# A change to a kernel

A Trainium2 kernel in raw Bass. Each change is traced through the code before it is run; then its result is given, and at the end why.

## The inputs

From the reference program:

~~~python
D_MODEL = 1024
BATCH = 1
SEQ = 512
DEPTH = 1
NSA_HEADS = 8
NSA_KV_HEADS = 2
NSA_GROUP = NSA_HEADS // NSA_KV_HEADS
HEAD_DIM = 64
CMP_BLOCK = 32
CMP_STRIDE = 16
CMP_HIDDEN = 256
SEL_BLOCK = 64
SEL_TOPK = 8
WINDOW = 256
WIN_QBLOCK = 128
FORCE_SCORE = 1.0e4
RET_HEADS = 4
RET_QK_DIM = 64
RET_V_DIM = 128
RET_CHUNK = 128
D_FF = 4 * D_MODEL
ROPE_THETA = 10000.0
EPS = 1e-6
NEG_INF = -1.0e30
NSA_Q_DIM = NSA_HEADS * HEAD_DIM
NSA_KV_DIM = NSA_KV_HEADS * HEAD_DIM
NSA_GATE_DIM = 3 * NSA_HEADS
RET_QK_WIDTH = RET_HEADS * RET_QK_DIM
RET_V_WIDTH = RET_HEADS * RET_V_DIM
MIX_WIDTH = NSA_Q_DIM + RET_V_WIDTH
IN_SIZES = [NSA_Q_DIM, NSA_KV_DIM, NSA_KV_DIM, NSA_KV_DIM, NSA_KV_DIM, NSA_KV_DIM, NSA_KV_DIM,
            NSA_GATE_DIM, RET_QK_WIDTH, RET_QK_WIDTH, RET_V_WIDTH, RET_V_WIDTH]
IN_WIDTH = sum(IN_SIZES)
MLSTM_HEADS = 4
MLSTM_WIDTH = D_MODEL
MLSTM_VDIM = MLSTM_WIDTH // MLSTM_HEADS
MLSTM_QKDIM = MLSTM_VDIM // 2
MLSTM_CONV = 4
MLSTM_CHUNK = 64
def setup_inputs(seed=0):
    out = dict(first_inputs(seed))
    for name, value in second_inputs(seed + 1).items():
        if name != "x":
            out[name + "_2"] = value
    return out
def setup_inputs(seed=0):
    import zlib
    import numpy as np
    out = dict(_drawn_inputs(seed))
    spreads = {}
    factors = {'q_norm_w': 8.0,
     'k_norm_w': 8.0,
     'cmp_pe_k': 30.894,
     'cmp_pe_v': 7.093,
     'ret_norm_w': 3.652}
    for name, (base, spread) in spreads.items():
        noise = np.random.default_rng([zlib.crc32(name.encode()), seed]).standard_normal(out[name].shape)
        drawn = base * np.exp(spread * noise) if base else spread * noise
        out[name] = __import__('jax').numpy.asarray(drawn.astype(out[name].dtype))
    for name, factor in factors.items():
        out[name] = (out[name] * factor).astype(out[name].dtype)
    return out
~~~

## The kernel

This version passes the check below. Parts that the changes do not touch are left out, as marked.

~~~python
import math
from contextlib import ExitStack
import numpy as np
import concourse.bass as bass
from concourse import mybir
F32 = mybir.dt.float32
F32R = mybir.dt.float32r
ALU = mybir.AluOpType
ACT = mybir.ActivationFunctionType
AX = mybir.AxisListType.X
P = 128
S = 512
NT = S // P
D = 1024
DC = D // P
TILE_BLOCKS = 16
TILE_COLS = TILE_BLOCKS * P
# ... lines 18 to 50 left out
CHUNKS = plan_chunks()
INDEX = {name: g for g, (name, _) in enumerate(CHUNKS)}
FIRST_BLOCK = np.concatenate([[0], np.cumsum([k for _, k in CHUNKS])]).tolist()
NTILES = FIRST_BLOCK[-1] // TILE_BLOCKS
assert FIRST_BLOCK[-1] % TILE_BLOCKS == 0
def last_tile(g):
    return (FIRST_BLOCK[g + 1] - 1) // TILE_BLOCKS
# ... lines 58 to 104 left out
def build(nc, d, out):
    ctx = ExitStack()
    with ctx:
        sems = {}
        def sem(name):
            if name not in sems:
                sems[name] = ctx.enter_context(nc.semaphore(name))
            return sems[name]
        base = [16512]
        def region(nbytes):
            at = base[0]
            base[0] += nbytes
            assert base[0] <= 229344, base[0]
# ... lines 118 to 123 left out
        RAW = 2
        raw = [new(f"raw{i}", [P, TILE_COLS]) for i in range(RAW)]
        whi = [new(f"whi{i}", [P, TILE_COLS], F32R) for i in range(2)]
        wlo = [new(f"wlo{i}", [P, TILE_COLS], F32R) for i in range(2)]
# ... lines 128 to 132 left out
        X = at("X", [P, NT, D], offX)
# ... lines 134 to 141 left out
        nmr = new("nmr", [P, NT])
        mv = new("mv", [P, NT, 2])
        sd = new("sd", [P, NT])
        dd = new("dd", [P, 8])
        AEC = new("AEC", [P, 2, NT, 4])
# ... lines 147 to 158 left out
        def rest(name, shape, dt=F32):
# ... lines 160 to 162 left out
            assert cur[0] <= 229344, (name, cur[0])
# ... lines 164 to 192 left out
        SUM = at("SUM", [P, 64], o + 13824)
        MX = at("MX", [P, 64], o + 14080)
        NM = at("NM", [P, 64], o + 14336)
# ... lines 196 to 227 left out
        assert cur[0] <= offJ + 12288
# ... lines 229 to 238 left out
        def iny(name, shape):
# ... lines 240 to 242 left out
            assert cur2[0] <= offY + 16384, name
# ... lines 244 to 252 left out
        GB = rest("GB", [P, 2, D])
# ... lines 254 to 261 left out
        def rd(t):
            return t.bitcast(F32)
# ... lines 264 to 285 left out
            def did(self, name):
                self.given[name] = self.given.get(name, 0) + 1
                return self.given[name]
            def due(self, name, k=1):
                self.waited[name] = self.waited.get(name, 0) + k
                return self.waited[name]
        @block.tensor
        def _(pe):
# ... lines 294 to 304 left out
            def gemm(name, hi, lo, before=None):
                g = INDEX[name]
                kn = CHUNKS[g][1]
                ps, where = bank("G")
                for k in range(kn):
                    b = FIRST_BLOCK[g] + k
                    t, c = b // TILE_BLOCKS, b % TILE_BLOCKS
                    if c == 0:
                        pe.wait_ge(sem("lo_split"), t + 1)
                    if before:
                        pe.wait_ge(sem(before), T.due(before))
                    wh, wl = (w[t % 2][:, c * P:(c + 1) * P] for w in (whi, wlo))
# ... lines 317 to 592 left out
        def _(act):
            A = Count()
            split = [0]
            def hi_upto(t):
                while split[0] <= min(t, NTILES - 1):
# ... lines 598 to 602 left out
                    act.activation(whi[n % 2][:], raw[n % RAW][:], ACT.Copy).then_inc(sem("hi_split"), 1)
                    split[0] += 1
            def take(name):
                hi_upto(last_tile(INDEX[name]) + 1)
                act.wait_ge(*full(name))
                return bank_of(name)
            def normed_out(s):
                act.wait_ge(sem("rstd_ready"), A.due("rstd_ready"))
                for i in (2, 3):
                    if s < 2:
                        act.activation(N[:, i, :], X[:, i, :], ACT.Copy, scale=sd[:, i:i + 1]).then_inc(sem("norm_rows_a"), 1)
                        act.wait_ge(sem("norm_rows_a"), A.did("norm_rows_a"))
                    else:
                        act.activation(N[:, i, :], X[:, i, :], ACT.Identity, scale=sd[:, i:i + 1],
                                              bias=nmr[:, i:i + 1]).then_inc(sem("norm_rows_a"), 1)
                        act.wait_ge(sem("norm_rows_a"), A.did("norm_rows_a"))
                hi_upto(last_tile(INDEX[["kc", "up0.0", "us0", "fv0.0"][s]]) + 1)
                if s == 2:
                    act.wait_ge(sem("mod_ready"), A.due("mod_ready"))
                for c in range(DC):
                    n = f"xT{s}.{c}"
                    act.wait_ge(*full(n))
                    ps = bank_of(n)
                    if c >= 2:
                        act.wait_ge(sem("A_ready"), [0, 8, 16, 32][s] + c - 1)
                    if s < 2:
                        ins = act.activation(Fb[c % 2][:], ps[:], ACT.Copy, scale=p_(["ln1", "ln2"][s], c))
                    else:
                        m = (s - 2) * 24
                        ins = act.activation(Fb[c % 2][:], ps[:], ACT.Identity, scale=mod[:, m + 8 + c:m + 9 + c],
                                             bias=mod[:, m + c:m + c + 1])
                    ins.then_inc(taken(n)[0], 1)
            def sqrt_sd():
# ... lines 636 to 641 stand in the diff
            sqrt_sd()
            normed_out(0)
            def a_post1(n, c):
                if n in NORMED:
                    act.wait_ge(*full(f"ssq_{n}"))
                    ps = bank_of(f"ssq_{n}")
                    if NORMED.index(n):
                        act.wait_ge(sem("rs_used"), A.due("rs_used"))
                    ins = act.activation(RS[:], ps[:], ACT.Sqrt, bias=eps["rms"])
                    ins.then_inc(taken(f"ssq_{n}")[0], 1)
                elif n in TURNED:
                    act.wait_ge(*full(f"turn_{n}"))
                    ps = bank_of(f"turn_{n}")
                    if n == "gate":
                        ins = act.activation(GT[:], ps[:, 0:96].rearrange("p (i c) -> p i c", i=NT), ACT.Copy)
                    elif n[0] == "v":
                        ins = act.activation(VT[:, "sw".index(n[1])], ps[:].rearrange("p (i c) -> p i c", i=NT),
                                             ACT.Copy)
                    else:
                        ins = act.activation(RV[:, :, int(n[2])], ps[:].rearrange("p (i c) -> p i c", i=NT),
                                             ACT.Copy)
                    ins.then_inc(taken(f"turn_{n}")[0], 1)
            for c, n in enumerate(WIN):
                ps = take(n)
                f = F4[c % 4]
                if c >= 4:
# ... lines 668 to 718 left out
            for i in range(NT + 1):
                if i < NT:
# ... lines 721 to 723 left out
                    act.activation(cP[i % 2][:], cS[i % 2][:], ACT.Exp, scale=DH ** -0.5).then_inc(sem("ce_ready"), 1)
# ... lines 725 to 729 left out
            def exps(u):
# ... lines 731 to 734 left out
                act.activation(Pr[u % 3][:, 0:n], sS[u % 3][:, 0:n], ACT.Exp, scale=DH ** -0.5,
                                      bias=NM[:, u:u + 1], accum_out=SUM[:, u:u + 1]).then_inc(sem("e_done"), 1)
# ... lines 737 to 750 left out
            for h in range(RET_H):
                act.wait_ge(sem("rvar_ready"), A.due("rvar_ready"))
                act.activation(sd[:], sd[:], ACT.Sqrt).then_inc(sem("sd_ready"), 1)
                act.wait_ge(sem("sd_ready"), A.did("sd_ready"))
            def back_out(name, buf, scale=1.0, wait=None):
# ... lines 756 to 758 left out
                act.activation(buf, ps[:], ACT.Copy, scale=scale).then_inc(taken(name)[0], 1)
            for n in range(DC):
                back_out(f"wout{n}", G4[n % 4][:], wait=f"wout{n - 4}T" if n >= 4 else None)
            sqrt_sd()
# ... lines 763 to 791 left out
            sqrt_sd()
            normed_out(2)
            for c in range(4):
                ps = take(f"us{c}")
                act.activation(U[:, c], ps[:], ACT.Identity, bias=p_("b_us", c)).then_inc(taken(f"us{c}")[0], 1)
            ps = take("if")
            act.activation(IF[:], ps[:], ACT.Identity, bias=p_("b_if")).then_inc(taken("if")[0], 1)
# ... lines 799 to 803 left out
            hi_upto(last_tile(INDEX[SPILLED[2]]))
            act.wait_ge(sem("bb_ready"), A.due("bb_ready"))
            act.wait_ge(*full("cT1"))
            for k, name in enumerate(SPILLED + [""]):
                if name:
# ... lines 809 to 812 left out
                    act.activation(stage[k % 3][:], ps[:], ACT.Identity if kind == "xm" else ACT.Sigmoid,
                                          bias=p_(f"b_{kind}", n)).then_inc(taken(name)[0], 1)
# ... lines 815 to 817 left out
                if k == 9:
                    act.wait_ge(sem("if_d"), A.due("if_d"))
                    act.activation(gr[0][32:36], gr[0][32:36], ACT.Exp, scale=-1.0).then_inc(sem("act_step"), 1)
                    act.wait_ge(sem("act_step"), A.did("act_step"))
                    act.activation(gr[0][32:36], gr[0][32:36], ACT.Ln, bias=1.0).then_inc(sem("if_a"), 1)
# ... lines 823 to 851 left out
            def head_decay(h):
                act.wait_ge(sem("nb_ready"), A.due("nb_ready"))
                nb = bank_of(f"nb{h}")
                for j in range(NT):
                    n = S - j * P
                    if n > P:
                        ins = act.activation(E[h % 2][:, TRI[j] + P:TRI[j] + n], nb[:, (j + 1) * P:S], ACT.Exp,
                                             bias=AEC[:, 0, j, h:h + 1])
                    if j == NT - 2:
                        ins.then_inc(taken(f"nb{h}")[0], 1)
                    act.activation(E[h % 2][:, TRI[j]:TRI[j] + P], NBd[:, j, :], ACT.Exp,
                                          bias=AEC[:, 0, j, h:h + 1]).then_inc(sem("e_ready"), 1)
                    act.wait_ge(sem("e_ready"), A.did("e_ready"))
            def head_qk(h):
                for x, n in enumerate((f"mq{h}", f"mk{h}")):
                    ps = take(n)
                    act.activation(QK[:, x], ps[:], ACT.Copy, scale=[ML_DK ** -0.5, 1.0][x]).then_inc(taken(n)[0], 1)
# ... lines 869 to 873 left out
            for h in range(ML_H):
# ... lines 875 to 879 left out
                    head_decay(h + 1)
                act.wait_ge(sem("rvar_ready"), A.due("rvar_ready"))
                act.activation(sd[:], sd[:], ACT.Sqrt).then_inc(sem("sd_ready"), 1)
                act.wait_ge(sem("sd_ready"), A.did("sd_ready"))
                act.wait_ge(sem("hf_ready"), A.due("hf_ready"))
                if h:
                    act.wait_ge(*full(f"hT{h - 1}.1"))
                for i in range(NT):
                    ps = bank_of(f"mn{h}.{i}")
                    act.activation(H[:, i, :], ps[:, 0:ML_DV], ACT.Identity, scale=sd[:, i:i + 1],
                                          bias=nmr[:, i:i + 1]).then_inc(taken(f"mn{h}.{i}")[0], 1)
                for c in range(2):
                    act.wait_ge(sem("hf_out"), A.due("hf_out"))
                    act.activation(Bhi[:, 2 * h + c], Fb[c][:], ACT.Copy).then_inc(sem("hf_hi"), 1)
                    act.wait_ge(sem("hf_hi"), A.did("hf_hi"))
                if h < ML_H - 2:
                    head_qk(h + 2)
            for n in range(DC):
                for x, nm, fn, bias in [(1, "gv", ACT.Copy, None), (2, "gg", ACT.Sigmoid, None),
                                        (0, "md", ACT.Copy, None)]:
                    ps = take(f"{nm}{n}")
                    if x == 1:
                        act.wait_ge(sem("g8_free"), A.due("g8_free"))
                    kw = {"bias": p_(bias, n)} if bias else {}
                    act.activation(G8[x][:], ps[:], fn, **kw).then_inc(taken(f"{nm}{n}")[0], 1)
            act.wait_ge(sem("g8_free"), A.due("g8_free"))
# ... lines 906 to 913 stand in the diff
                    ps = take(f"fv{g}.{j}")
                    if g or j:
                        act.wait_ge(sem("fb_done"), A.due("fb_done"))
                    act.activation(FV[:], ps[:], ACT.Copy).then_inc(taken(f"fv{g}.{j}")[0], 1)
                    ps = take(f"fg{g}.{j}")
                    act.activation(GP[:, 2:2 + S], ps[:], ACT.Copy).then_inc(taken(f"fg{g}.{j}")[0], 1)
                    act.wait_ge(sem("fc_ready"), A.due("fc_ready"))
                    act.activation(FG[:], FG[:], ACT.Gelu_apprx_tanh).then_inc(sem("fg_ready"), 1)
                    act.wait_ge(sem("fg_ready"), A.did("fg_ready"))
                for n in range(DC):
                    ps = take(f"fd{g}.{n}")
                    v = g * 8 + n
                    if v >= 2:
# ... lines 927 to 939 stand in the diff
            tt, ts, stt = dve.tensor_tensor, dve.tensor_scalar, dve.scalar_tensor_tensor
            def quarter_stats(q, tiles=range(NT)):
                for i in tiles:
                    dve.bn_stats(st4[:, i, q, :], X[:, i, q * 256:(q + 1) * 256]).then_inc(sem("dve_step"), 1)
                    dve.wait_ge(sem("dve_step"), v.did("dve_step"))
            def row_stats(rms):
                for i in range(NT - 1):
                    dve.bn_aggr(mv[:, i, :], st4[:, i].rearrange("p a b -> p (a b)"))
                dve.bn_aggr(mv[:, NT - 1, :], st4[:, NT - 1].rearrange("p a b -> p (a b)")).then_inc(sem("dve_step"), 1)
                dve.wait_ge(sem("dve_step"), v.did("dve_step"))
                if rms:
                    tt(sd[:], mv[:, :, 0], mv[:, :, 0], ALU.mult).then_inc(sem("dve_step"), 1)
                    dve.wait_ge(sem("dve_step"), v.did("dve_step"))
                    tt(sd[:], sd[:], mv[:, :, 1], ALU.add).then_inc(sem("dve_step"), 1)
                    dve.wait_ge(sem("dve_step"), v.did("dve_step"))
                    ts(sd[:], sd[:], RMS_EPS, None, ALU.add).then_inc(sem("var_ready"), 1)
                    dve.wait_ge(sem("var_ready"), v.did("var_ready"))
                else:
                    ts(sd[:], mv[:, :, 1], LN_EPS, None, ALU.add).then_inc(sem("var_ready"), 1)
                    dve.wait_ge(sem("var_ready"), v.did("var_ready"))
                dve.wait_ge(sem("sd_ready"), v.due("sd_ready"))
                dve.reciprocal(sd[:], sd[:]).then_inc(sem("dve_step"), 1)
                dve.wait_ge(sem("dve_step"), v.did("dve_step"))
            def norm_rows(s):
                rms = s < 2
                row_stats(rms)
                if rms:
                    dve.sem_inc(sem("rstd_ready"), 1)
                else:
                    stt(nmr[:], mv[:, :, 0], -1.0, sd[:], ALU.mult, ALU.mult).then_inc(sem("rstd_ready"), 1)
                    dve.wait_ge(sem("rstd_ready"), v.did("rstd_ready"))
                for i in range(2):
                    if rms:
                        ins = ts(N[:, i, :], X[:, i, :], sd[:, i:i + 1], None, ALU.mult)
                    else:
                        ins = ts(N[:, i, :], X[:, i, :], mv[:, i, 0:1], sd[:, i:i + 1], ALU.subtract, ALU.mult)
# ... lines 976 to 978 left out
            def split_to(hi, lo, f, name):
                dve.tensor_copy(hi, f).then_inc(sem("dve_step"), 1)
                dve.wait_ge(sem("dve_step"), v.did("dve_step"))
                tt(lo, f, rd(hi), ALU.subtract).then_inc(sem(name), 1)
                dve.wait_ge(sem(name), v.did(name))
            def normed_in(s):
                for c in range(DC):
                    pool_, b, k = product[f"xT{s}.{c}"]
                    dve.wait_ge(sem(f"free_{pool_}{b}"), k)
                    dve.tensor_copy(Ahi[:, c], Fb[c % 2][:]).then_inc(sem("dve_step"), 1)
                    dve.wait_ge(sem("dve_step"), v.did("dve_step"))
                    tt(Alo[:, c], Fb[c % 2][:], rd(Ahi[:, c]), ALU.subtract).then_inc(sem("A_ready"), 1)
# ... lines 991 to 1009 left out
                tt(o, f[:], rope[:, 0], ALU.mult).then_inc(sem("dve_step"), 1)
                dve.wait_ge(sem("dve_step"), v.did("dve_step"))
# ... lines 1012 to 1015 left out
            for c, n in enumerate(WIN + ["", ""]):
                if 1 <= c <= len(WIN) and WIN[c - 1] in NORMED:
                    m = WIN[c - 1]
                    dve.wait_ge(*taken(f"ssq_{m}"))
                    dve.reciprocal(RS[:], RS[:]).then_inc(sem("dve_step"), 1)
                    dve.wait_ge(sem("dve_step"), v.did("dve_step"))
                    w = p_("qn") if m[0] == "q" else p_("kn", ["kc", "ks", "kw"].index(m))
                    f = F4[(c - 1) % 4]
                    stt(f[:], f[:], w, RS[:], ALU.mult, ALU.mult).then_inc(sem("rope_in"), 1)
# ... lines 1025 to 1038 left out
                        ts(kcp[w][:, lp], view[:, 2 * l, :, half:half + NCMP], p_(pe_, lp), None, ALU.add).then_inc(sem("dve_step"), 1)
                        dve.wait_ge(sem("dve_step"), v.did("dve_step"))
# ... lines 1041 to 1048 left out
            dve.memset(HVr[:], 0.0).then_inc(sem("dve_step"), 1)
            dve.wait_ge(sem("dve_step"), v.did("dve_step"))
# ... lines 1051 to 1054 left out
                                           HK[1][:, hc, g, :].unsqueeze(1).to_broadcast([P, REP, NCMP])).then_inc(sem("dve_step"), 1)
                    dve.wait_ge(sem("dve_step"), v.did("dve_step"))
# ... lines 1057 to 1059 left out
            def cmp_scores(i):
# ... lines 1061 to 1068 left out
                dve.tensor_reduce(m8[0][:], c[:], AX, ALU.max).then_inc(sem("dve_step"), 1)
                dve.wait_ge(sem("dve_step"), v.did("dve_step"))
                tt(c[:], c[:], m8[0][:].unsqueeze(2).to_broadcast([P, HEADS, NCMP_PAD]), ALU.subtract).then_inc(sem("cs_ready"), 1)
# ... lines 1072 to 1076 left out
                dve.tensor_reduce(m8[1][:], c[:], AX, ALU.add).then_inc(sem("dve_step"), 1)
                dve.wait_ge(sem("dve_step"), v.did("dve_step"))
                dve.reciprocal(m8[2][:], m8[1][:]).then_inc(sem("dve_step"), 1)
                dve.wait_ge(sem("dve_step"), v.did("dve_step"))
                tt(m8[3][:], m8[2][:], GT[:, i, 0:8], ALU.mult)
                tt(c[:], c[:], m1, ALU.mult).then_inc(sem("dve_step"), 1)
                dve.wait_ge(sem("dve_step"), v.did("dve_step"))
# ... lines 1084 to 1107 left out
                dve.reciprocal(MX[:, u:u + 1], SUM[:, u:u + 1]).then_inc(sem("dve_step"), 1)
                dve.wait_ge(sem("dve_step"), v.did("dve_step"))
# ... lines 1110 to 1113 left out
            def mixed(i):
# ... lines 1115 to 1118 left out
                dve.tensor_copy(Bhi[:, 0:4, cols], o4).then_inc(sem("dve_step"), 1)
                dve.wait_ge(sem("dve_step"), v.did("dve_step"))
                tt(Blo[:, 0:4, cols], o4, rd(Bhi[:, 0:4, cols]), ALU.subtract).then_inc(taken(f"o{i}")[0], 1)
# ... lines 1122 to 1141 left out
            def group_norm(h):
# ... lines 1143 to 1145 left out
                    dve.bn_stats(st4[:, i, 0, :], ps[:, i * P:(i + 1) * P]).then_inc(sem("dve_step"), 1)
                    dve.wait_ge(sem("dve_step"), v.did("dve_step"))
                for i in range(NT):
                    dve.bn_aggr(mv[:, i, :], st4[:, i, 0, :]).then_inc(sem("dve_step"), 1)
                    dve.wait_ge(sem("dve_step"), v.did("dve_step"))
                ts(sd[:], mv[:, :, 1], RMS_EPS, None, ALU.add).then_inc(sem("rvar_ready"), 1)
                dve.wait_ge(sem("rvar_ready"), v.did("rvar_ready"))
                dve.wait_ge(sem("sd_ready"), v.due("sd_ready"))
                dve.reciprocal(sd[:], sd[:]).then_inc(sem("dve_step"), 1)
                dve.wait_ge(sem("dve_step"), v.did("dve_step"))
                if h:
                    dve.wait_ge(*full(f"mixT{3 + h}"))
                for i in range(NT):
                    ins = ts(YN[:, i, :], ps[:, i * P:(i + 1) * P], mv[:, i, 0:1], sd[:, i:i + 1],
                             ALU.subtract, ALU.mult)
# ... lines 1161 to 1164 left out
            def retention_out(h):
                dve.wait_ge(*full(f"mixT{4 + h}"))
                ps = bank_of(f"mixT{4 + h}")
                stt(Fb[0][:], ps[:], p_("retn", h), RG[:, h], ALU.mult, ALU.mult).then_inc(taken(f"mixT{4 + h}")[0], 1)
# ... lines 1169 to 1178 left out
            def back_in(name, n, alpha=None):
                dve.wait_ge(*full(f"{name}T"))
                ps = bank_of(f"{name}T")
                x = X[:, :, n * P:(n + 1) * P]
# ... lines 1183 to 1185 left out
                else:
                    ins = stt(x, x, alpha, t, ALU.mult, ALU.add)
# ... lines 1188 to 1211 left out
            def s5_angles():
                dve.wait_ge(sem("s5_a"), v.due("s5_a"))
                tt(c16(1), lre, c16(0), ALU.mult).then_inc(sem("dve_step"), 1)
                dve.wait_ge(sem("dve_step"), v.did("dve_step"))
                tt(c16(2), lim, c16(0), ALU.mult).then_inc(sem("s5_d"), 1)
                dve.wait_ge(sem("s5_d"), v.did("s5_d"))
                ts(c16(8), c16(2), 1.0 / (2 * math.pi), ROUND, ALU.mult, ALU.add).then_inc(sem("dve_step"), 1)
                dve.wait_ge(sem("dve_step"), v.did("dve_step"))
                ts(c16(8), c16(8), ROUND, None, ALU.subtract).then_inc(sem("dve_step"), 1)
                dve.wait_ge(sem("dve_step"), v.did("dve_step"))
                c1 = 6.28125
                c2 = round((2 * math.pi - c1) * 2.0 ** 20) / 2.0 ** 20
                c3 = 2 * math.pi - c1 - c2
                for k in (c1, c2, c3):
                    stt(c16(2), c16(8), -k, c16(2), ALU.mult, ALU.add).then_inc(sem("dve_step"), 1)
                    dve.wait_ge(sem("dve_step"), v.did("dve_step"))
                ts(c16(5), c16(2), math.pi - 1e-6, -math.pi + 1e-6, ALU.min, ALU.max).then_inc(sem("dve_step"), 1)
                dve.wait_ge(sem("dve_step"), v.did("dve_step"))
                stt(c16(6), c16(5), -1.0, c16(5), ALU.mult, ALU.max).then_inc(sem("dve_step"), 1)
                dve.wait_ge(sem("dve_step"), v.did("dve_step"))
                ts(c16(6), c16(6), -1.0, math.pi / 2, ALU.mult, ALU.add).then_inc(sem("s5_d"), 1)
                dve.wait_ge(sem("s5_d"), v.did("s5_d"))
            def s5_factors():
                dve.wait_ge(sem("s5_a"), v.due("s5_a", 3))
                tt(ar1, mag, co, ALU.mult).then_inc(sem("dve_step"), 1)
                dve.wait_ge(sem("dve_step"), v.did("dve_step"))
                ts(ar1, ar1, 1.0, None, ALU.subtract).then_inc(sem("dve_step"), 1)
                dve.wait_ge(sem("dve_step"), v.did("dve_step"))
                tt(ai, mag, si, ALU.mult).then_inc(sem("dve_step"), 1)
                dve.wait_ge(sem("dve_step"), v.did("dve_step"))
                tt(den, lre, lre, ALU.mult).then_inc(sem("dve_step"), 1)
                dve.wait_ge(sem("dve_step"), v.did("dve_step"))
                tt(t1, lim, lim, ALU.mult).then_inc(sem("dve_step"), 1)
                dve.wait_ge(sem("dve_step"), v.did("dve_step"))
                tt(den, den, t1, ALU.add).then_inc(sem("dve_step"), 1)
                dve.wait_ge(sem("dve_step"), v.did("dve_step"))
                dve.reciprocal(den, den).then_inc(sem("dve_step"), 1)
                dve.wait_ge(sem("dve_step"), v.did("dve_step"))
                for z, (a, b_, op) in ((zr, (ar1, ai, ALU.add)), (zi, (ai, ar1, ALU.subtract))):
                    tt(t1, a, lre, ALU.mult).then_inc(sem("dve_step"), 1)
                    dve.wait_ge(sem("dve_step"), v.did("dve_step"))
                    tt(t2, b_, lim, ALU.mult).then_inc(sem("dve_step"), 1)
                    dve.wait_ge(sem("dve_step"), v.did("dve_step"))
                    tt(z, t1, t2, op).then_inc(sem("dve_step"), 1)
                    dve.wait_ge(sem("dve_step"), v.did("dve_step"))
                    tt(z, z, den, ALU.mult).then_inc(sem("dve_step"), 1)
                    dve.wait_ge(sem("dve_step"), v.did("dve_step"))
                dve.tensor_copy(pw[:, 0, 0], co).then_inc(sem("dve_step"), 1)
                dve.wait_ge(sem("dve_step"), v.did("dve_step"))
                dve.tensor_copy(pw[:, 0, 1], si).then_inc(sem("dve_step"), 1)
                dve.wait_ge(sem("dve_step"), v.did("dve_step"))
                for m in range(8):
                    tt(t1, pw[:, m, 0], pw[:, m, 0], ALU.mult).then_inc(sem("dve_step"), 1)
                    dve.wait_ge(sem("dve_step"), v.did("dve_step"))
                    tt(t2, pw[:, m, 1], pw[:, m, 1], ALU.mult).then_inc(sem("dve_step"), 1)
                    dve.wait_ge(sem("dve_step"), v.did("dve_step"))
                    tt(pw[:, m + 1, 0], t1, t2, ALU.subtract).then_inc(sem("dve_step"), 1)
                    dve.wait_ge(sem("dve_step"), v.did("dve_step"))
                    tt(t1, pw[:, m, 0], pw[:, m, 1], ALU.mult).then_inc(sem("dve_step"), 1)
# ... lines 1271 to 1287 left out
                tt(sg[:, 0, :, 3], t1, t2, ALU.subtract).then_inc(sem("dve_step"), 1)
# ... lines 1289 to 1298 left out
            def s5_inputs():
# ... lines 1300 to 1308 left out
                tt(bri[0][:], bri[0][:], b0, ALU.subtract).then_inc(sem("dve_step"), 1)
# ... lines 1310 to 1314 left out
            def s5_double(e, k0, k1):
# ... lines 1316 to 1327 left out
                tt(c_new, c_new, a, ALU.subtract).then_inc(sem("dve_step"), 1)
# ... lines 1329 to 1345 left out
            for g, kg in enumerate(FF1_GROUPS):
                for j in range(kg):
# ... lines 1348 to 1353 left out
                    tt(Blo[:, j], r[:], rd(Bhi[:, j]), ALU.subtract).then_inc(sem("B_ready"), 1)
# ... lines 1355 to 1414 left out
            def conv(h):
# ... lines 1416 to 1420 left out
                for t in range(1, 4):
                    for c in range(2):
                        stt(CA[:, c], XM[h % 2][:, c, t:t + S], p_("cw", 4 * (k + c) + t), CA[:, c],
# ... lines 1424 to 1428 left out
            def gate_rows(part):
                f_, i_ = IF[32:36, :], IF[0:4, :]
                if part == 1:
                    dve.wait_ge(*taken("if"))
                    stt(gr[0][32:36, :], f_, -1.0, f_, ALU.mult, ALU.max).then_inc(sem("if_d"), 1)
# ... lines 1434 to 1437 left out
                    dve.wait_ge(sem("dve_step"), v.did("dve_step"))
                elif part == 2:
                    dve.wait_ge(sem("if_a"), v.due("if_a"))
                    tt(gr[1][32:36, :], gr[1][32:36, :], gr[0][32:36, :], ALU.subtract).then_inc(sem("dve_step"), 1)
                    dve.wait_ge(sem("dve_step"), v.did("dve_step"))
                    dve.tensor_tensor_scan(f_, dd[32:36, 2:3].to_broadcast([4, S]), gr[1][32:36, :],
                                                  0.0, ALU.mult, ALU.add).then_inc(sem("if_d"), 1)
                    dve.wait_ge(sem("if_d"), v.did("if_d"))
                else:
                    dve.wait_ge(sem("if_a"), v.due("if_a"))
                    tt(gr[1][0:4, :], i_, gr[0][0:4, :], ALU.subtract).then_inc(sem("dve_step"), 1)
                    dve.wait_ge(sem("dve_step"), v.did("dve_step"))
                    dve.tensor_tensor_scan(i_, gr[1][0:4, :], gr[1][0:4, :], 0.0, ALU.max, ALU.max).then_inc(sem("dve_step"), 1)
                    dve.wait_ge(sem("dve_step"), v.did("dve_step"))
                    stt(gr[0][0:4, :], gr[0][0:4, :], -1.0, i_, ALU.mult, ALU.subtract).then_inc(sem("if_d"), 1)
                    dve.wait_ge(sem("if_d"), v.did("if_d"))
                    ts(i_, i_, -1.0, None, ALU.mult).then_inc(sem("negM_ready"), 1)
                    dve.wait_ge(sem("negM_ready"), v.did("negM_ready"))
            def s5_out(cc):
                dve.wait_ge(*full(f"s5y{cc}"))
                ps = bank_of(f"s5y{cc}")
                stt(U[:, cc], U[:, cc], p_("s5d", cc), ps[:], ALU.mult, ALU.add).then_inc(taken(f"s5y{cc}")[0], 1)
                dve.wait_ge(*taken(f"s5y{cc}"))
                dve.sem_inc(sem("s5f_ready"), 1)
            for k in range(S5_CHUNKS):
                cc, m = divmod(k, 4)
# ... lines 1464 to 1476 stand in the diff
                br, bi = bank_of(f"bu0.{k}"), bank_of(f"bu1.{k}")
                tt(zr_[:], br[:], C[:], ALU.mult)
                tt(ta[:], bi[:], SN[:], ALU.mult)
                tt(zi_[:], bi[:], C[:], ALU.mult).then_inc(taken(f"bu1.{k}")[0], 1)
                dve.wait_ge(*taken(f"bu1.{k}"))
                tt(tb[:], br[:], SN[:], ALU.mult).then_inc(taken(f"bu0.{k}")[0], 1)
                dve.wait_ge(*taken(f"bu0.{k}"))
                tt(zr_[:], zr_[:], ta[:], ALU.add)
                tt(zi_[:], zi_[:], tb[:], ALU.subtract).then_inc(sem("dve_step"), 1)
                dve.wait_ge(sem("dve_step"), v.did("dve_step"))
                decay_ = mag[:, k:k + 1].to_broadcast([P, S])
                dve.tensor_tensor_scan(ta[:], decay_, zr_[:], 0.0, ALU.mult, ALU.add)
                dve.tensor_tensor_scan(tb[:], decay_, zi_[:], 0.0, ALU.mult, ALU.add).then_inc(sem("dve_step"), 1)
                dve.wait_ge(sem("dve_step"), v.did("dve_step"))
                if k:
                    if k % 4 == 0:
                        dve.wait_ge(*full(f"s5y{cc - 1}"))
                    else:
                        dve.wait_ge(sem("xs_used"), v.due("xs_used"))
                tt(xx[0][:], ta[:], C[:], ALU.mult)
                tt(zr_[:], tb[:], SN[:], ALU.mult)
                tt(xx[1][:], ta[:], SN[:], ALU.mult)
                tt(zi_[:], tb[:], C[:], ALU.mult).then_inc(sem("dve_step"), 1)
                dve.wait_ge(sem("dve_step"), v.did("dve_step"))
                tt(xx[0][:], xx[0][:], zr_[:], ALU.subtract)
                tt(xx[1][:], xx[1][:], zi_[:], ALU.add).then_inc(sem("xs_ready"), 1)
# ... lines 1503 to 1522 left out
            def conv_out(h):
                for c in range(2):
# ... lines 1525 to 1529 left out
                    tt(XCl[:, c], CA[:, c], rd(XCh[:, c]), ALU.subtract).then_inc(sem("xc_ready"), 1)
# ... lines 1531 to 1547 left out
            def values_out(h):
# ... lines 1549 to 1559 left out
                for i in range(NT - 1):
                    dve.bn_aggr(mv[:, i, :], st4[:, i, 0, :])
                dve.bn_aggr(mv[:, NT - 1, :], st4[:, NT - 1, 0, :]).then_inc(sem("dve_step"), 1)
                dve.wait_ge(sem("dve_step"), v.did("dve_step"))
                tt(sd[:], mv[:, :, 1], dd[:, 4:8], ALU.mult).then_inc(sem("dve_step"), 1)
                dve.wait_ge(sem("dve_step"), v.did("dve_step"))
                tt(sd[:], sd[:], dd[:, 4:8], ALU.mult).then_inc(sem("dve_step"), 1)
                dve.wait_ge(sem("dve_step"), v.did("dve_step"))
                ts(sd[:], sd[:], LN_EPS, None, ALU.add).then_inc(sem("rvar_ready"), 1)
                dve.wait_ge(sem("rvar_ready"), v.did("rvar_ready"))
                dve.wait_ge(sem("sd_ready"), v.due("sd_ready"))
                dve.reciprocal(sd[:], sd[:]).then_inc(sem("dve_step"), 1)
                dve.wait_ge(sem("dve_step"), v.did("dve_step"))
                tt(sd[:], sd[:], dd[:, 4:8], ALU.mult).then_inc(sem("dve_step"), 1)
                dve.wait_ge(sem("dve_step"), v.did("dve_step"))
                stt(nmr[:], mv[:, :, 0], -1.0, sd[:], ALU.mult, ALU.mult).then_inc(sem("hf_ready"), 1)
                dve.wait_ge(sem("hf_ready"), v.did("hf_ready"))
            def head_out(h):
                dve.wait_ge(sem(f"so_in{h % 2}"), v.due(f"so_in{h % 2}", 32))
                for c in range(2):
# ... lines 1580 to 1582 left out
                    stt(Fb[c][:], ps[:], p_("mg", k), SO[:, h % 2, c], ALU.mult, ALU.mult).then_inc(taken(f"hT{h}.{c}")[0], 1)
# ... lines 1584 to 1586 left out
            def head_low(h):
                for c in range(2):
                    k = 2 * h + c
                    dve.wait_ge(sem("hf_hi"), v.due("hf_hi"))
                    tt(Blo[:, k], Fb[c][:], rd(Bhi[:, k]), ALU.subtract).then_inc(sem("B_ready"), 1)
# ... lines 1592 to 1600 left out
                if h < ML_H - 2:
                    conv(h + 2)
                if h < ML_H - 1:
                    diagonal(h + 1)
                values_out(h)
                if h < ML_H - 2:
                    conv_out(h + 2)
                head_out(h)
            head_low(ML_H - 1)
            dve.sem_inc(sem("heads_done"), 1)
            dve.sem_inc(sem("g8_free"), 1)
            for n in range(DC):
                dve.wait_ge(*taken(f"md{n}"))
                dve.wait_ge(sem(f"gates_in{n % 3}"), 32 * (n // 3 + 1))
                tt(Y[:, n], G8[0][:], gates[:, n % 3, 0], ALU.mult).then_inc(sem("dve_step"), 1)
                dve.wait_ge(sem("dve_step"), v.did("dve_step"))
                tt(G8[1][:], G8[1][:], G8[2][:], ALU.mult).then_inc(sem("dve_step"), 1)
                dve.wait_ge(sem("dve_step"), v.did("dve_step"))
                tt(G8[1][:], G8[1][:], gates[:, n % 3, 1], ALU.mult).then_inc(sem("dve_step"), 1)
                dve.wait_ge(sem("dve_step"), v.did("dve_step"))
                tt(Y[:, n], Y[:, n], G8[1][:], ALU.add).then_inc(sem("dve_step"), 1)
                dve.wait_ge(sem("dve_step"), v.did("dve_step"))
                dve.sem_inc(sem("g8_free"), 1)
                split_to(Ahi[:, n], Alo[:, n], Y[:, n], "A_ready")
            for n in range(DC):
# ... lines 1626 to 1637 stand in the diff
            for q in range(4):
                quarter_stats(q)
            norm_rows(3)
            normed_in(3)
            dve.memset(GP[:, 0:2], 0.0).then_inc(sem("dve_step"), 1)
            dve.wait_ge(sem("dve_step"), v.did("dve_step"))
            for g, kg in enumerate(FF2_GROUPS):
                for j in range(kg):
                    k = g * 8 + j
                    dve.wait_ge(*taken(f"fg{g}.{j}"))
                    ts(FG[:], GP[:, 0:S], p_("fcw", 3 * k), p_("fcb", k), ALU.mult, ALU.add).then_inc(sem("dve_step"), 1)
                    dve.wait_ge(sem("dve_step"), v.did("dve_step"))
                    stt(FG[:], GP[:, 1:1 + S], p_("fcw", 3 * k + 1), FG[:], ALU.mult, ALU.add).then_inc(sem("dve_step"), 1)
                    dve.wait_ge(sem("dve_step"), v.did("dve_step"))
                    stt(FG[:], GP[:, 2:2 + S], p_("fcw", 3 * k + 2), FG[:], ALU.mult, ALU.add).then_inc(sem("fc_ready"), 1)
                    dve.wait_ge(sem("fc_ready"), v.did("fc_ready"))
                    dve.wait_ge(sem("fg_ready"), v.due("fg_ready"))
                    tt(FG[:], FG[:], FV[:], ALU.mult).then_inc(sem("dve_step"), 1)
                    dve.wait_ge(sem("dve_step"), v.did("dve_step"))
                    split_to(Bhi[:, j], Blo[:, j], FG[:], "B_ready")
                    dve.sem_inc(sem("fb_done"), 1)
                for n in range(DC):
                    dve.wait_ge(*taken(f"fd{g}.{n}"))
                    f = G8[(g * 8 + n) % 2]
                    if g == 0:
# ... lines 1663 to 1673 left out
        def _(sp):
            L = Count()
            def tiles(a, b):
                pairs = (b - a) // 2
                if a >= RAW and pairs > 2:
                    with sp.Fori(0, pairs) as pair:
                        for x in range(2):
                            slot = (a + x) % RAW
                            sp.wait_ge(sem("lo_split"), pair * 2 + (a + x - RAW + 1))
                            sp.dma_start(raw[slot][:], d["ws"][bass.ds(pair * 2 + (a + x), 1)]
                                         .rearrange("o p n -> (o p) n")).then_inc(sem(f"raw_in{slot}"), 16)
                    a += 2 * pairs
                for t in range(a, b):
                    if t >= RAW:
                        sp.wait_ge(sem("lo_split"), t - RAW + 1)
                    sp.dma_start(raw[t % RAW][:], d["ws"][t]).then_inc(sem(f"raw_in{t % RAW}"), 16)
            def at_chunk(name):
                return FIRST_BLOCK[INDEX[name]] // TILE_BLOCKS
            xv = d["x"].rearrange("(i p) n -> i p n", p=P)
            for i in range(NT):
                sp.dma_start(X[:, i, :], xv[i]).then_inc(sem(f"x_in{i}"), 16)
# ... lines 1695 to 1701 left out
            n_win = last_tile(INDEX[WIN[-1]]) + 2
# ... lines 1703 to 1710 left out
            for i in range(NT):
                sp.dma_start(X[:, i, :], xv[i]).then_inc(sem("x_again"), 16)
            n_out = last_tile(INDEX["wout7"]) + 2
# ... lines 1714 to 1727 left out
            n_ff1 = last_tile(INDEX["dn3.7"]) + 2
            tiles(n_out + 24, n_ff1)
            n_s5 = last_tile(INDEX[SPILLED[-1]]) + 2
# ... lines 1731 to 1748 left out
            tiles(n_s5, n_s5 + 1)
            for h in range(2, ML_H):
                sp.wait_ge(sem("conv_done"), L.due("conv_done"))
                sp.wait_ge(*taken(f"v{h - 2}.1"))
                load_xm(h)
            for h in range(2, ML_H):
                sp.wait_ge(sem("so_used"), L.due("so_used"))
                load_so(h)
                tiles(n_s5 + h - 1, n_s5 + h)
            n_heads = n_s5 + 3
            sp.wait_ge(sem("heads_done"), L.due("heads_done"))
            for x, nm in enumerate(("ln1g", "ln1b")):
                sp.dma_start(GB[:, x], d[nm].partition_broadcast(P)).then_inc(sem("gb_in"), 16)
            n_mix = last_tile(INDEX["mix7"]) + 2
            for n in range(DC):
                if n >= 3:
                    sp.wait_ge(sem("g8_free"), n - 1)
                for x, nm in enumerate(("ga", "gb")):
                    sp.dma_start(gates[:, n % 3, x], spill[SPILLED.index(f"{nm}{n}")])\
                      .then_inc(sem(f"gates_in{n % 3}"), 16)
                tiles(n_heads + n, n_heads + n + 1)
            tiles(n_heads + DC, n_mix)
            sp.wait_ge(sem("gb_used"), L.due("gb_used"))
            for x, nm in enumerate(("ln2g", "ln2b")):
                sp.dma_start(GB[:, x], d[nm].partition_broadcast(P)).then_inc(sem("gb_in"), 16)
# ... lines 1774 to 1780 stand in the diff
    sizes = [512] + [128] * 6 + [24, 256, 256, 512, 512]
    off = np.concatenate([[0], np.cumsum(sizes)])
    part = {n: w["w_in"][:, off[i]:off[i + 1]] for i, n in enumerate(
        ["q", "kc", "vc", "ks", "vs", "kw", "vw", "gate", "rq", "rk", "rv", "rg"])}
    w2 = w["w_in_2"]
    part2 = {"xm": w2[:, 0:1024], "om": w2[:, 1024:2048], "us": w2[:, 2056:2568], "ga": w2[:, 2568:3592],
             "gb": w2[:, 3592:4616]}
    def cols(a, n):
        return a[:, n * P:(n + 1) * P]
    def of(name):
        head, _, rest_ = name.partition(".")
        if name in ("kc", "vc", "ks", "kw", "vs", "vw"):
            return part[name]
        if name[0] == "q":
            r = int(name[1])
            q = part["q"].reshape(D, GROUPS, REP, DH)[:, :, r]
            return q.reshape(D, P)
        if name == "gate":
            return np.concatenate([part["gate"], np.zeros((D, P - 24), np.float32)], 1)
        if name[:2] in ("rq", "rk", "rv", "rg"):
            return cols(part[name[:2]], int(name[2]))
        if name[:4] == "wout":
            return cols(w["w_out"], int(name[4]))
        if name[:2] == "up":
            return cols(w["w_up"], 8 * int(head[2:]) + int(rest_))
# ... lines 1806 to 1833 left out
    for name, kn in CHUNKS:
        a = of(name)
        assert a.shape == (kn * P, P), (name, a.shape)
        blocks.append(a.reshape(kn, P, P))
    b = np.concatenate(blocks, 0).reshape(NTILES, TILE_BLOCKS, P, P)
    return np.ascontiguousarray(b.transpose(0, 2, 1, 3).reshape(NTILES, P, TILE_COLS))
def lay_out(inputs):
# ... lines 1841 to 1863 left out
    assert par.shape == (P, NPAR)
# ... lines 1865 to 1892 left out
~~~

## The check

Each version is built for the chip and then run in the instruction-level simulator with its race detector on. The run must end, and the outputs must be finite and agree with the reference within bounds. A version can fail by a data race, a semaphore race, a deadlock, NaN or inf, wrong values, a read of memory that it has not written, or a refusal by the build. The simulator fills memory that was never written with NaN and refuses most reads of bytes that still belong to an earlier tile.

## Change 1, to the kernel above

~~~diff
--- before.py
+++ after.py
@@ -636,6 +636,11 @@
                 act.wait_ge(sem("var_ready"), A.due("var_ready"))
                 act.activation(sd[:], sd[:], ACT.Sqrt).then_inc(sem("sd_ready"), 1)
                 act.wait_ge(sem("sd_ready"), A.did("sd_ready"))
+            def norm_last_tile():
+                act.wait_ge(sem("ln_ready"), A.due("ln_ready"))
+                act.activation(X[:, NT - 1, :], X[:, NT - 1, :], ACT.Identity, scale=sd[:, NT - 1:NT],
+                                      bias=nmr[:, NT - 1:NT]).then_inc(sem("ln_scaled"), 1)
+                act.wait_ge(sem("ln_scaled"), A.did("ln_scaled"))
             act.wait_ge(sem("con_in"), A.due("con_in", 16))
             act.wait_ge(sem("par_in"), A.due("par_in", 16))
             hi_upto(0)
@@ -906,8 +911,9 @@
             for n in range(DC):
                 back_out(f"mix{n}", G8[n % 2][:], scale=mod[:, 16 + n:17 + n],
                          wait=f"mix{n - 2}T" if n >= 2 else None)
-            for i in range(2):
-                sqrt_sd()
+            sqrt_sd()
+            norm_last_tile()
+            sqrt_sd()
             normed_out(3)
             for g, kg in enumerate(FF2_GROUPS):
                 for j in range(kg):
@@ -927,13 +933,28 @@
                         act.wait_ge(sem("fd_used"), v - 1)
                     act.activation(G8[v % 2][:], ps[:], ACT.Copy, scale=mod[:, 40 + n:41 + n]).then_inc(taken(f"fd{g}.{n}")[0], 1)
             sqrt_sd()
+            norm_last_tile()
         @block.gpsimd
         def _(pool):
-            with pool.Fori(0, NTILES // 2) as pair:
-                for slot in range(2):
-                    pool.wait_ge(sem("hi_split"), pair * 2 + (slot + 1))
-                    pool.tensor_tensor(wlo[slot][:], raw[slot][:], rd(whi[slot][:]), ALU.subtract)\
-                        .then_inc(sem("lo_split"), 1)
+            def low_parts(a, b):
+                with pool.Fori(0, (b - a) // 2) as pair:
+                    for slot in range(2):
+                        pool.wait_ge(sem("hi_split"), pair * 2 + (a + slot + 1))
+                        pool.tensor_tensor(wlo[slot][:], raw[slot][:], rd(whi[slot][:]), ALU.subtract)\
+                            .then_inc(sem("lo_split"), 1)
+            def gain_and_bias(k):
+                x = X[:, NT - 1, :]
+                pool.wait_ge(sem("ln_scaled"), k)
+                pool.wait_ge(sem("gb_in"), 32 * k)
+                pool.tensor_tensor(x, x, GB[:, 0], ALU.mult).then_inc(sem("pool_step"), 1)
+                pool.wait_ge(sem("pool_step"), k)
+                pool.tensor_tensor(x, x, GB[:, 1], ALU.add).then_inc(sem("ln_tile"), 1)
+            n_mix = last_tile(INDEX["mix7"]) + 2
+            assert n_mix % 2 == 0 and NTILES % 2 == 0
+            low_parts(0, n_mix)
+            gain_and_bias(1)
+            low_parts(n_mix, NTILES)
+            gain_and_bias(2)
         @block.vector
         def _(dve):
             v = Count()
@@ -1464,13 +1485,13 @@
                 C4, S4, a4, b4 = (t[:].rearrange("p (s t) -> p s t", s=4) for t in (C, SN, ta, tb))
                 gc, gs = (seg[:, x, k, :].unsqueeze(2).to_broadcast([P, 4, P]) for x in range(2))
                 c1, s1 = (ring_step[x][:, k, :].unsqueeze(1).to_broadcast([P, 4, P]) for x in range(2))
-                tt(a4, gs, s1, ALU.mult)
+                tt(a4[:, 1:4], gs[:, 1:4], s1[:, 1:4], ALU.mult)
                 tt(C4, gc, c1, ALU.mult)
-                tt(b4, gs, c1, ALU.mult)
+                tt(b4[:, 1:4], gs[:, 1:4], c1[:, 1:4], ALU.mult)
                 tt(S4, gc, s1, ALU.mult).then_inc(sem("dve_step"), 1)
                 dve.wait_ge(sem("dve_step"), v.did("dve_step"))
-                tt(C4, C4, a4, ALU.subtract)
-                tt(S4, S4, b4, ALU.add).then_inc(sem("dve_step"), 1)
+                tt(C4[:, 1:4], C4[:, 1:4], a4[:, 1:4], ALU.subtract)
+                tt(S4[:, 1:4], S4[:, 1:4], b4[:, 1:4], ALU.add).then_inc(sem("dve_step"), 1)
                 dve.wait_ge(sem("dve_step"), v.did("dve_step"))
                 dve.wait_ge(*full(f"bu0.{k}"))
                 dve.wait_ge(*full(f"bu1.{k}"))
@@ -1626,12 +1647,15 @@
                 back_in(f"mix{n}", n, ALPHA)
             def layer_norm(x):
                 row_stats(False)
+                stt(nmr[:], mv[:, :, 0], -1.0, sd[:], ALU.mult, ALU.mult).then_inc(sem("ln_ready"), 1)
+                dve.wait_ge(sem("ln_ready"), v.did("ln_ready"))
                 dve.wait_ge(sem("gb_in"), v.due("gb_in", 32))
-                for i in range(NT):
+                for i in range(NT - 1):
                     stt(X[:, i, :], X[:, i, :], mv[:, i, 0:1], GB[:, 0], ALU.subtract, ALU.mult).then_inc(sem("dve_step"), 1)
                     dve.wait_ge(sem("dve_step"), v.did("dve_step"))
                     stt(X[:, i, :], X[:, i, :], sd[:, i:i + 1], GB[:, 1], ALU.mult, ALU.add).then_inc(sem("x_final"), 1)
                     dve.wait_ge(sem("x_final"), v.did("x_final"))
+                dve.wait_ge(sem("ln_tile"), x + 1)
                 if not x:
                     dve.sem_inc(sem("gb_used"), 1)
             layer_norm(0)
@@ -1774,7 +1798,10 @@
             tiles(n_mix, NTILES)
             ov = out.rearrange("(i p) n -> i p n", p=P)
             for i in range(NT):
-                sp.wait_ge(sem("x_final"), NT + 1 + i)
+                if i < NT - 1:
+                    sp.wait_ge(sem("x_final"), NT + i)
+                else:
+                    sp.wait_ge(sem("ln_tile"), 2)
                 sp.dma_start(ov[i], X[:, i, :]).then_inc(sem("out_done"), 16)
             sp.wait_ge(sem("out_done"), 16 * NT)
 def stream_weights(w):
~~~

### Trace

1. The diff, in order:
- ACT gains `norm_last_tile()`. It reads `sd` and `nmr`, rewrites `X[:, 3, :]`, waits `ln_ready` and increments `ln_scaled`.
- After the `mix` back_outs, ACT's two `sqrt_sd()` become sqrt, norm_last_tile, sqrt. A further norm_last_tile follows the final sqrt.
- Pool's single `Fori` is cut at `n_mix`. `gain_and_bias(1)` and `(2)` follow the parts and use `X[:, 3, :]`, `GB`, `pool_step` and `ln_tile`.
- DVE's S5 phase products are limited to segments 1:4 for `a4`, `b4` and the two combines.
- `layer_norm` writes `nmr`, handles tiles 0..2 only and waits `ln_tile`.
- SP's output waits become `NT + i` for tiles 0..2, and `ln_tile` 2 for tile 3.

2. ACT's order against DVE. Layer norm 0 runs `row_stats(False)`: DVE raises `var_ready`, ACT takes the root, DVE waits `sd_ready`, then takes the reciprocal and waits for it. The new `stt(nmr[:], mv[:, :, 0], -1.0, sd[:], ...)` raises `ln_ready` to 1. ACT's `A.due("ln_ready")` is 1 on the first call and 2 on the second, matching two DVE increments. ACT's next `sqrt_sd` belongs to `norm_rows(3)`, which DVE reaches only after layer_norm(0) returns. The pairing of roots is kept, so no wait is taken out of turn.

3. Are `sd` and `nmr` overwritten while ACT reads them? DVE ends layer_norm with `dve.wait_ge(sem("ln_tile"), x + 1)`. Pool raises `ln_tile` after waiting `ln_scaled` k, which ACT raises on completion of the activation. The next write of `sd`, in `norm_rows(3)`, therefore follows ACT's read. Earlier readers of `nmr` are the head loops and `normed_out(3)`. The first are followed by the `mn` taken increments, the PE transposes and DVE's wait on `full(hT...)` in the head path (partly left out, used by the passing row statistics). The second is followed by ACT's `taken(xT3.c)` increments, which `normed_in(3)` waits for. The overwrite is closed by these increments.

4. The bytes of `X[:, 3, :]`. DVE's writers and statistics finish before `ln_ready`, because `row_stats` waits on `bn_aggr` of those statistics. ACT rewrites the tile in place: one source, same pattern, fp32, with scale and bias as `[P,1]` operands, which the Trainium skill's ScalarE page allows. It computes x·sd − mean·sd, equal to (x − mean)·sd. Pool waits `ln_scaled` k, multiplies by `GB[:, 0]`, waits `pool_step` k, then adds `GB[:, 1]`. The Trainium skill's GPSIMD page says consecutive Pool instructions are no barrier between the cores; here the wait is present, and each core also keeps to its own partitions. All operands are SBUF. DVE meanwhile touches only tiles 0, 1 and 2. `quarter_stats` in the next stage reads tile 3 after `ln_tile`. ACT's own read of `X[:, 3]` in `normed_out(3)` comes after `rstd_ready`, which DVE raises after that wait. No unordered pair remains.

5. `GB` and `gb_in`. SP issues two loads, reaching 32. Pool's wait is `32 * k` = 32, the full count of both, and DVE's is the same. SP reloads `GB` only after `gb_used`, which DVE raises after `ln_tile` 1, hence after Pool's last read. Could the second pair's increments satisfy Pool's first wait? They are issued only after Pool has passed it. For k = 2, 64 is the total of all four. This closes.

6. The Pool split: can it deadlock? `n_mix = last_tile(mix7) + 2`. ACT's `take("mix7")` calls `hi_upto(last_tile + 1)`, splitting tiles 0..n_mix − 1, so `hi_split` reaches n_mix. In `low_parts(0, n_mix)` the first waits are 1 and 2, and the last pair waits n_mix − 1 and n_mix. SP loads up to n_mix before it waits `gb_used`, by `tiles(n_heads + DC, n_mix)`. PE's mix work needs `lo_split` up to last_tile + 1 = n_mix − 1, which Pool gives. Pool then blocks on `ln_scaled` 1, needing only mix, DVE and ACT. No earlier consumer asks for tile n_mix.

7. After it, DVE raises `gb_used`, and SP loads tile n_mix when `lo_split` ≥ n_mix − 1, which is already met. ACT's `hi_upto` in `normed_out(3)` raises `hi_split` to n_mix + 1 or more. Pool's second loop waits n_mix + 1 with slot 0, the right slot because n_mix is even by the assertion. The last trip waits NTILES, reached as ACT's takes of the final chunks run `hi_upto`. ACT then does its last `norm_last_tile`, and Pool is free to serve it. No cycle appears.

8. Does `assert n_mix % 2 == 0 and NTILES % 2 == 0` hold? `plan_chunks` is left out, and several chunk sizes with it, so the parity cannot be formed from printed lines. The old `Fori(0, NTILES // 2)` served every tile, which supports NTILES even. For n_mix the question stays open as a build refusal.

9. S5 segments. With `a4[:, 0]` no longer written, is it read? The combine reads `a4[:, 1:4]` only, and `ta` and `tb` are fully written later by `tt(ta[:], bi[:], SN[:])` and its pair. Segment 0 now gives C = gc·c1 and S = gc·s1, right if cos is 1 and sin is 0 there. `pw` doubles through 8 steps, so `pw[7]` and `pw[8]` are phases 128 and 256; `sg[:, 0, :, 3]` is a difference of two products, which fits 384 = 128 + 256. Segment 0 would then have phase 0. Its initialisation is in left-out lines, but four segments of 128 columns fit that reading. Values stay the same. The waits after `tt(S4, gc, s1)` and after the add remain.

10. Output waits. Layer 0 now raises `x_final` 3 times. Layer 1 tile i raises it to 3 + i + 1 = 4 + i, and SP waits `NT + i` = 4 + i for i = 0, 1, 2. Tile 3 waits `ln_tile` 2, raised by Pool's add on completion. Each count is exact and each increment is waited by DVE before the next, so no store reads an early tile.

11. Weighing: the riskiest new access is Pool's in-place update of `X[:, 3, :]` between ACT and later DVE and SP readers. `pool.wait_ge(sem("ln_scaled"), k)` before it and the `ln_tile` waits after it close it. The residual doubt is the parity assertion, resting on unseen chunk sizes, and the unseen segment-0 initialisation. The forecast is that the version passes.

Verdict before the run: it passes the check (chance of passing: 83 in 100).

### Result

The version passed the check.

## Why change 1 passed

A near version deadlocked:

~~~text
DeadlockException: Deadlock detected!
simulate(): machine quiescent with 45 timeline(s) still parked — deadlock:
  core 0 I-13437: parked on SemWait { wait: SyncWait { sync_type: semaphore, id: 106, ant_name: Some("full_T3"), wait_mode: sem_ge_imm, wait_value: Some(59), wait_reg: None }, receive_overhead_ns: 7 }
  core 0 I-14403: parked on SemWait { wait: SyncWait { sync_type: semaphore, id: 218, ant_name: Some("gb_used"), wait_mode: sem_ge_imm, wait_value: Some(1), wait_reg: None }, receive_overhead_ns: 0 }
[cut]
~~~

From that version to this one:

~~~diff
--- before.py
+++ after.py
@@ -950,5 +950,6 @@
                 pool.wait_ge(sem("pool_step"), k)
                 pool.tensor_tensor(x, x, GB[:, 1], ALU.add).then_inc(sem("ln_tile"), 1)
-            n_mix = last_tile(INDEX["mix7"]) + 1
+            n_mix = last_tile(INDEX["mix7"]) + 2
+            assert n_mix % 2 == 0 and NTILES % 2 == 0
             low_parts(0, n_mix)
             gain_and_bias(1)
~~~

The riskiest place is the cut of Pool's single loop at `n_mix`. Pool works in order, so it must finish every low part that the mix stage needs before it blocks on `pool.wait_ge(sem("ln_scaled"), k)`, because ACT raises `ln_scaled` only after the mix results have passed through PE and DVE. The rule comes from the code: `pool.Fori(0, (b - a) // 2)` handles pairs, so an odd count drops its last tile.

Call mix7's last tile L. Now `n_mix` is L + 2, and the assertion holds in the passing build, so L is even. Pool serves tiles 0 to L + 1, and PE's wait, `pe.wait_ge(sem("lo_split"), t + 1)`, gets the L + 1 it needs.

The near version used L + 1, which is odd. Its `// 2` left L low parts, tiles 0 to L − 1. PE would wait for L + 1 while Pool waited for `ln_scaled` 1, which needs PE. The message shows `gb_used` parked at 1: SP's own bound, still L + 2, let it load and then stop there. The instruction parked on `full_T3` at 59 is likely DVE or ACT waiting for a PE result; the cut message does not name Pool's or PE's wait.

On a chip. No chip run of this version is shown, and a pass in the simulator leaves that open.

The trace in hindsight. The forecast was right. Step 6 decided it: with `n_mix` = L + 2 the first loop ends at wait L + 2, and PE needs L + 1. Step 3's list of the earlier readers of `nmr` is one short: `normed_out(2)` also takes `bias=nmr[:, i:i + 1]`, since only `s < 2` skips it. ACT waits for those reads on `norm_rows_a` before it enters the head loops, so that step's conclusion stands. Step 8 left the parity open, and it is the very point on which the near version failed; the passing build settles that `n_mix` and `NTILES` are even. Step 7's "n_mix + 1 or more" rested on the unprinted chunk order: if fv0.0 ends in mix7's last tile, `hi_upto` reaches only `n_mix` there, and later takes supply the rest. Step 9's segment-0 phase was a guess on left-out lines, and the outputs within bounds support it. The counts of steps 5 and 10 (32 and 64; 4 + i) recount correctly.

To carry over. When a pairwise producer loop is cut to insert a blocking task on the same in-order engine, count the items served after floor division and check that they cover everything the inserted wait depends on.
